# Transformer mixing layers and three FFNs with weights split in two parts

A Trainium2 kernel in raw Bass, and a series of changes to it. Each change is traced through the code, then its result is given.

The kernel keeps the residual `h` on chip and streams the projection weights as numbered granules through the three slots of `raw`. SP loads granule `n`, the Scalar engine's `hi` copies it into `w_hi`, and the Vector engine's `lo` or Pool's `lo_pool` writes the remainder into `w_lo`. The PE then multiplies three part products into the banks of `ps`. Besides `raw_in` for the loads, three counting semaphores order this ring: `hi_ready`, `lo_ready` and `products_done`, where a count of `n + 1` stands for granules 0 to `n`. Attention units, normalisations and gates run between the granules on the same in-order engine queues and have semaphores of their own.

## The inputs

The reference program's inputs, by name, type and shape:

~~~text
x: float32 [1, 256, 1024]
positions: int32 [1, 256]
norm_mix_g: float32 [1, 1024]
w_in: float32 [1, 1024, 3816]
idx_k_norm_g: float32 [1, 64]
q_a_norm_g: float32 [1, 256]
kv_a_norm_g: float32 [1, 128]
w_uq: float32 [1, 256, 8, 96]
w_uk: float32 [1, 128, 8, 64]
w_uv: float32 [1, 128, 8, 64]
w_branch_a: float32 [1, 512, 1024]
w_branch_b: float32 [1, 512, 1024]
w_out: float32 [1, 1024, 1024]
norm_ffn_g: float32 [1, 1024]
w_up: float32 [1, 1024, 5632]
conv_w: float32 [1, 3, 5632]
conv_b: float32 [1, 5632]
w_down: float32 [1, 2816, 1024]
norm_final_g: float32 [1024]
norm_mix_2: float32 [2, 1024]
norm_ffn_2: float32 [2, 1024]
hgrn_w_in_2: float32 [1, 1024, 4096]
hgrn_lb_logits_2: float32 [2, 1024]
hgrn_out_norm_2: float32 [1, 1024]
hgrn_w_out_2: float32 [1, 1024, 1024]
moba_w_in_2: float32 [1, 1024, 3072]
moba_w_out_2: float32 [1, 1024, 1024]
rel_bias_table_2: float32 [32, 8]
ffn_w13_2: float32 [2, 1024, 5632]
ffn_w2_2: float32 [2, 2816, 1024]
final_norm_2: float32 [1024]
~~~

## The kernel

This version passes the check below. Parts that the changes do not touch are left out, as marked.

~~~python
from contextlib import ExitStack
import concourse.bass as bass
import numpy as np
from concourse import mybir
F32 = mybir.dt.float32
F32R = mybir.dt.float32r
I32 = mybir.dt.int32
ALU = mybir.AluOpType
ACT = mybir.ActivationFunctionType
AX_X = mybir.AxisListType.X
P = 128
S = 256
TT = S // P
D = 1024
DC = D // P
NF = 2816
PAIRS = NF // 256
HEADS = 8
KV_HEADS = 2
HD = 64
TOPK = min(256, S // 4)
BQ = 96
MOBA_SCALE = 128 ** -0.5
EPS = 1e-6
NBUCKET = 32
BIAS_LEN = 384
C_AQ, C_AK, C_AV, C_IQ, C_IK, C_IW, C_CQ, C_CKV, C_KR, C_G, C_END = (
    0, 512, 640, 768, 1280, 1344, 1352, 1608, 1736, 1768, 3816)
C_QB = 768
MASKED = 1.0e38
TAKEN = -3.0e38
FAR = 1.0e30
V_MIX1, V_FFN1, V_MIX2, V_FFN2, V_OUT, V_LB, V_CQ, V_CKV = 0, 8, 16, 32, 48, 56, 72, 74
K_ID, K_REV, K_BUCKET, K_FREQ, K_END = 0, 128, 256, 256 + BIAS_LEN, 256 + BIAS_LEN + 24
LEVELS = [64, 32, 16, 8, 4, 2, 1]
# ... lines 36 to 56 left out
    def mark(name):
        at[name] = len(g)
    def token_blocks(name, layer, c0, c1):
        for c in range(c0, c1, 512):
            for k in (0, 4):
                g.append((name, layer, k, 4, c, min(512, c1 - c)))
    def feature_blocks(name, layer, c0, c1):
        for c in range(c0, c1, 256):
            g.append((name, layer, 0, DC, c, 256))
# ... lines 66 to 120 left out
def build(nc, a, out):
    granules, G = plan_granules()
    RING = 3
    GW = 2048
    ahead2 = {17: (9,), 18: (10,), 19: (11,), 20: (12,), 21: (13, 14), 23: (15,)}
    with ExitStack() as ctx:
        def sb(name, shape, dt=F32):
            return ctx.enter_context(nc.sbuf_tensor(name, shape, dt))
# ... lines 129 to 142 left out
        ps = ctx.enter_context(nc.psum_tensor("ps", [P, 8, 512], F32))
        bias_scratch = nc.dram_tensor("bias_scratch", (HEADS, BIAS_LEN), F32, kind="Internal").ap()
# ... lines 145 to 179 left out
        Q = region(0, HEADS, S)
        K = region(2048, HEADS, S)
        CUM = region(4096, HEADS, S)
        E = region(6144, 2, HEADS, S)
# ... lines 184 to 198 left out
        ssq6, var6, rstd6 = stat[:, 54:60], stat[:, 60:66], stat[:, 66:72]
        w_idx = stat[:, 72:88]
        top8 = stat[:, 88:104]
        rowmax = stat[:, 104:108]
        neg_max = stat[:, 108:112]
        row_sum = stat[:, 112:116]
        row_inv = stat[:, 116:120]
        lb = stat[:, 120:128]
        lb_rest = stat[:, 128:136]
        lb_tmp = stat[:, 136:152]
        minus_half = stat[:, 152:158]
        pos_col = stat[:, 158:160]
        trig = sb("trig", [P, 2, TT, 24])
        ang = sb("ang", [P, 4, TT * 24])
        pos_i = sb("pos_i", [P, TT], I32)
        table = sb("table", [NBUCKET + 1, HEADS])
        names = """small_in pos_in const_in gain_in table_in masks_in final_in final2_in bias_out bias_in out_done
            setup vrow_T vcol_done bias_ps bias_sb table_set trig_ready see_ready
            hi_ready lo_ready products_done
            ssq_ready var_ready rstd_ready xn_ready xt_done xhi_ready xlo_ready h_added h_final
            proj_copied gate_copied ssq6_ready var6_ready rstd6_ready c_scaled idx_ready qk_ready kr_ready
            group_done group_copied dots_done relu_done relu_used mask_ready qb_copied qb_ready kv_copied
            scores_done scores_used neg_ready exp_done prob_ready probT_done probT_copied pv_done o_copied
            ohi_ready olo_ready
            conv_first conv_step conv_done mo_lo ob_lo tile0_done yb_copied gate_sig b_gated gated hid_ready hhi_ready hlo_ready
            f_sig f_ready logf_done cum_ready q_ready e_ready e_exp x_ready pairs_done pairs_used
            cross_done cross_copied inp_copied og_copied o_done lb_ready
            mqk_copied mv_copied mo_hi dve_step act_step pool_step""".split()
        s = {n: ctx.enter_context(nc.semaphore(n)) for n in names}
        raw_in = [ctx.enter_context(nc.semaphore(f"raw_in{i}")) for i in range(RING)]
        x_in = [ctx.enter_context(nc.semaphore(f"x_in{i}")) for i in range(TT)]
        block = ctx.enter_context(nc.Block())
        def granule_views(n):
            name, layer, k0, kc, c0, cols = granules[n]
            dst = raw[:, n % RING, 0:kc * cols].rearrange("p (c n) -> p c n", c=kc)
            return dst, cols
        def turn_bank(k):
            return 4 if k in (2, 3, 5, 7) else 0
        def f32(ap):
            return ap.bitcast(F32)
        class Chain:
            def __init__(self, eng, sem):
                self.eng, self.sem, self.n = eng, sem, 0
            def __call__(self, ins):
                self.n += 1
                ins.then_inc(self.sem, 1)
                self.eng.wait_ge(self.sem, self.n)
        @block.sync
        def _(sp):
            def load(n, i=None, step=None):
                name, layer, k0, kc, c0, cols = granules[n]
                more = 0 if i is None else 6 * i
                w = a[name][layer]
                if name in ("w_uq", "w_uk", "w_uv"):
                    w = w.rearrange("r h d -> r (h d)")
                if i is None:
                    src = w[k0 * P:(k0 + kc) * P, c0:c0 + cols]
                elif step == "columns":
                    src = w[k0 * P:(k0 + kc) * P, bass.ds(sp.snap(i * 512 + c0), cols)]
                else:
                    src = w[bass.ds(sp.snap(i * 512 + k0 * P), kc * P), c0:c0 + cols]
                dst, _ = granule_views(n)
                src = src.rearrange("(c p) n -> p c n", p=P)
                if n >= RING:
                    sp.wait_ge(s["lo_ready"], more + (n - RING + 1))
                sp.dma_start(dst, src).then_inc(raw_in[n % RING], 16)
            def load_ffn(n0):
                for n in range(n0, n0 + 5):
                    load(n)
                with sp.Fori(0, 4) as i:
                    for j in range(6):
                        load(n0 + 5 + j, i, "columns" if j % 3 < 2 else "rows")
                for n in range(n0 + 29, n0 + 33):
                    load(n)
            for t in range(TT):
                sp.dma_start(h[:, t, :], a["x"][0, P * t:P * t + P, :]).then_inc(x_in[t], 16)
            for n in range(G["ffn0"]):
                load(n)
            load_ffn(G["ffn0"])
            for n in range(G["hf"], G["ffn1"]):
                load(n)
            load_ffn(G["ffn1"])
            for n in range(G["mq"], G["ffn2"]):
                load(n)
            load_ffn(G["ffn2"])
            sp.wait_ge(s["h_final"], 4)
            sp.dma_start(out[0].rearrange("(t p) d -> p t d", p=P), h[:, :, :]).then_inc(s["out_done"], 16)
            sp.wait_ge(s["out_done"], 16)
        @block.gpsimd
        def _(pool):
            then = Chain(pool, s["pool_step"])
            def power(src, dst, ready, n, signal):
                w = src.shape[1]
                pool.wait_ge(ready, n)
                pool.tensor_tensor(dst, src, minus_half[:, 0:w], ALU.pow).then_inc(signal, 1)
# ... lines 294 to 299 left out
            pool.wait_ge(s["setup"], 2)
            def inverse_rms(m):
                for t in range(TT):
                    c = 2 * m + t
                    power(var[:, c:c + 1], rstd[:, c:c + 1], s["var_ready"], c + 1, s["rstd_ready"])
            inverse_rms(0)
            power(var6, rstd6, s["var6_ready"], 1, s["rstd6_ready"])
            pool.wait_ge(s["trig_ready"], 1)
            pool.wait_ge(s["proj_copied"], 4)
            def rotate(x, heads, width, off, half, freq):
                v = x.rearrange("p t (h w) -> p t h w", w=width)
                x1, x2 = v[:, :, :, off:off + half], v[:, :, :, off + half:off + 2 * half]
                n = TT * heads * half
                t = [pool_tmp[:, i, 0:n].rearrange("p (t h w) -> p t h w", t=TT, w=half) for i in range(4)]
                cos = trig[:, 0, :, freq:freq + half].unsqueeze(2).broadcast_to((P, TT, heads, half))
                sin = trig[:, 1, :, freq:freq + half].unsqueeze(2).broadcast_to((P, TT, heads, half))
                pool.tensor_tensor(t[0], x1, cos, ALU.mult)
                pool.tensor_tensor(t[1], x2, sin, ALU.mult)
                pool.tensor_tensor(t[2], x1, sin, ALU.mult)
                then(pool.tensor_tensor(t[3], x2, cos, ALU.mult))
                pool.tensor_tensor(x1, t[0], t[1], ALU.subtract)
                return pool.tensor_tensor(x2, t[2], t[3], ALU.add)
            rotate(proj[:, :, C_AQ:C_AV], 10, HD, 0, 8, 0).then_inc(s["qk_ready"], 1)
            pool.wait_ge(s["qk_ready"], 1)
            rotate(proj[:, :, C_KR:C_G], 1, 32, 0, 16, 8).then_inc(s["kr_ready"], 1)
            def lo_pool(first, count):
                pool.wait_ge(s["lo_ready"], first)
                for n in range(first, first + count):
                    _, _, _, kc, _, cols = granules[n]
                    sl = slice(0, kc * cols)
                    pool.wait_ge(s["hi_ready"], n + 1)
                    pool.tensor_tensor(w_lo[:, n % RING, sl], raw[:, n % RING, sl], f32(w_hi[:, n % RING, sl]), ALU.subtract).then_inc(s["lo_ready"], 1)
            g0 = G["gate"]
            lo_pool(g0 + 1, 9)
            pool.wait_ge(s["yb_copied"], 2)
            pool.wait_ge(s["gate_sig"], 4)
            pool.tensor_tensor(gates[:, :, D:2 * D], y_b, gates[:, :, D:2 * D], ALU.mult).then_inc(s["b_gated"], 1)
            lo_pool(g0 + 10, 2)
            for m in range(1, 4):
                inverse_rms(m)
            pool.wait_ge(s["cum_ready"], 1)
            cum = CUM.rearrange("p h t -> p (h t)")
            for lv, b in enumerate(LEVELS):
                if lv >= 2:
                    pool.wait_ge(s["pairs_done"], 4 * lv)
                c = cum.rearrange("p (g w) -> p g w", w=2 * b)
                e = E[:, lv % 2].rearrange("p h t -> p (h t)").rearrange("p (g w) -> p g w", w=2 * b)
                mid = c[:, :, b - 1:b].broadcast_to((P, HEADS * S // (2 * b), b))
                pool.tensor_tensor(e[:, :, b:2 * b], c[:, :, b:2 * b], mid, ALU.subtract)
                pool.tensor_tensor(e[:, :, 0:b], mid, c[:, :, 0:b], ALU.subtract).then_inc(s["e_ready"], 1)
            pool.wait_ge(s["pairs_done"], 4 * len(LEVELS))
            e = E[:, len(LEVELS) % 2]
            pool.tensor_copy(e[:, :, P:S], CUM[:, :, P:S])
            pool.tensor_tensor(e[:, :, 0:P], CUM[:, :, P - 1:P].broadcast_to((P, HEADS, P)), CUM[:, :, 0:P],
                               ALU.subtract).then_inc(s["e_ready"], 1)
            for m in range(4, 7):
                inverse_rms(m)
            lo_pool(G["mq"] + 9, 7)
            for m in range(7, 9):
                inverse_rms(m)
        @block.scalar
        def _(act):
            then = Chain(act, s["act_step"])
            def hi(n, i=None):
                more, turns = (0, 0) if i is None else (6 * i, 32 * i)
                _, _, _, kc, _, cols = granules[n]
                act.wait_ge(raw_in[n % RING], turns + 16 * (n // RING + 1))
                if n >= RING:
                    act.wait_ge(s["products_done"], more + (n - RING + 1))
                act.activation(w_hi[:, n % RING, 0:kc * cols], raw[:, n % RING, 0:kc * cols], ACT.Copy).then_inc(s["hi_ready"], 1)
            def hi_of(*ns):
                for n in ns:
                    hi(n)
            def operand_hi(k, gain):
                for c in range(DC):
                    if c % 2 == 0:
                        act.wait_ge(s["xt_done"], 4 * k + c // 2 + 1)
                    act.activation(x_hi[:, c, :], ps[:, turn_bank(k) + c // 2, 256 * (c % 2):256 * (c % 2) + 256], ACT.Copy,
                                   scale=1.0 if gain is None else vcol[:, 0, gain + c:gain + c + 1]).then_inc(s["xhi_ready"], 1)
            def squares(m, sem, before):
                for t in range(TT):
                    act.wait_ge(sem, before + t + 1)
                    act.activation(xn[:, t, :], h[:, t, :], ACT.Square,
                                   accum_out=ssq[:, 2 * m + t:2 * m + t + 1]).then_inc(s["ssq_ready"], 1)
            def units(first, count, scale, psum_scores, copy_o, extra):
                def exps(u):
                    act.wait_ge(s["neg_ready"], u + 1)
                    for j in range(2):
                        src, dst = psum_scores(u, j)
                        ins = act.activation(dst, src, ACT.Exp, scale=scale(u),
                                             bias=neg_max[:, 2 * (u % 2) + j:2 * (u % 2) + j + 1],
                                             accum_out=row_sum[:, 2 * (u % 2) + j:2 * (u % 2) + j + 1])
                    ins.then_inc(s["exp_done"], 1)
                def output(u):
                    act.wait_ge(s["pv_done"], u + 1)
                    copy_o(u)
                if first == 0:
                    exps(first)
                for u in range(first, first + count):
                    if u + 1 < first + count:
                        exps(u + 1)
                    if u > first:
                        output(u - 1)
                    act.wait_ge(s["probT_done"], u + 1)
                    n, dst = prob_T_of(u)
                    act.activation(dst, ps[:, u % 2, 0:n], ACT.Copy).then_inc(s["probT_copied"], 1)
                    extra(u)
                output(first + count - 1)
            def prob_T_of(u):
                if u < 16:
                    return 512, prob_T[:, u % 2].rearrange("p a b c -> p (a b c)")
                n = 256 if (u - 16) % 2 == 0 else 512
                return n, probm_T[:, u % 2].rearrange("p a b c -> p (a b c)")[:, 0:n]
# ... lines 413 to 435 left out
            def copy_proj(b):
                c0, c1 = 512 * b, min(512 * b + 512, C_G)
                act.wait_ge(s["products_done"], 2 * b + 2)
                bank = 4 + 2 * (b % 2)
                act.activation(proj[:, :, c0:c1], ps[:, bank:bank + 2, 0:c1 - c0], ACT.Copy).then_inc(s["proj_copied"], 1)
# ... lines 441 to 463 left out
            def copy_gate(b, last, bank):
                act.wait_ge(s["products_done"], last + 1)
                act.activation(gates[:, :, 512 * b:512 * b + 512], ps[:, bank:bank + 2, :], ACT.Copy).then_inc(s["gate_copied"], 1)
            copy_gate(0, G["gate0"] + 1, 4)
            def group(n, dst, src, last=True, **kw):
                act.wait_ge(s["group_done"], n + 1)
                ins = act.activation(dst, src, ACT.Copy, **kw)
                if last:
                    ins.then_inc(s["group_copied"], 1)
# ... lines 473 to 483 left out
            for c in range(3):
                act.wait_ge(s["group_done"], 6 + c // 2)
                act.activation(hid_hi[:, c, :], ps[:, (5 + c // 2) % 2, 256 * (c % 2):256 * (c % 2) + 256], ACT.Copy,
                               scale=vcol[:, 0, V_CQ + c:V_CQ + c + 1]).then_inc(s["hhi_ready"], 1)
            group(7, kb_T[HD:BQ, :, :], ps[HD:BQ, 1, 0:S].unsqueeze(1).broadcast_to((BQ - HD, HEADS, S)))
            group(8, ka_T.rearrange("p a b -> p (a b)"), ps[0:HD, 0, :])
# ... lines 490 to 507 left out
            def scores1(u, j):
                return prob[:, u % 2, j, :], prob[:, u % 2, j, :]
            def copy_o1(u):
                t, j = u % 2, (u % 8) // 2
                dst = (hid_hi if u < 8 else o_T)[:, j, P * t:P * t + P]
                act.activation(dst, ps[:, 4 + u % 2, 0:P], ACT.Copy).then_inc(s["o_copied"], 1)
            bb, ba = G["branch_b"], G["branch_a"]
            def copy_yb(c):
                act.wait_ge(s["products_done"], bb + c + 1)
                act.activation(y_b[:, :, 512 * c:512 * c + 512], ps[:, 6:8, :], ACT.Copy).then_inc(s["yb_copied"], 1)
            def fill_work(u):
                if u < 2:
# ... lines 520 to 532 left out
            for b in range(4):
                act.activation(gates[:, :, 512 * b:512 * b + 512], gates[:, :, 512 * b:512 * b + 512],
                               ACT.Sigmoid).then_inc(s["gate_sig"], 1)
            hi_of(ba + 2, ba + 3, ba + 4)
            operand_hi(1, None)
# ... lines 538 to 543 left out
            def ffn(n0, f):
                def post(p, n_gate, i=None):
# ... lines 546 to 549 left out
                    if f == 0:
                        act.wait_ge(s["products_done"], done + (n_gate + 1))
                        for ft in range(4):
# ... lines 553 to 558 left out
                            act.activation(conv[:, par, ft, :], ps[:, 2 * par + ft // 2, 256 * (ft % 2):256 * (ft % 2) + 256],
                                           ACT.Identity, scale=last, bias=bias_c).then_inc(s["conv_first"], 1)
                        act.wait_ge(s["conv_done"], more + P0 + 1)
                        act.activation(act_g[:, par, :], conv[:, par, 0:2, :].rearrange("p a b -> p (a b)"), ACT.Silu).then_inc(s["gated"], 1)
                    else:
                        act.wait_ge(s["products_done"], done + (n_gate + 1))
                        act.activation(act_g[:, par, :], ps[:, 2 * par, :], ACT.Silu).then_inc(s["gated"], 1)
                def post_hi(p, i=None):
                    par = p % 2
                    P0 = PAIRS * f + p
                    more = 0 if i is None else 2 * i
                    act.wait_ge(s["hid_ready"], more + P0 + 1)
                    act.activation(hid_hi[:, 2 * par:2 * par + 2, :].rearrange("p a b -> p (a b)"), hid[:, par, :],
                                   ACT.Copy).then_inc(s["hhi_ready"], 1)
                hi(n0 + 3)
                post(0, n0)
# ... lines 575 to 594 left out
            def hi_next(n):
                if n < G["end"]:
                    hi(n)
# ... lines 598 to 617 left out
            def exp_level(lv):
                act.wait_ge(s["e_ready"], lv + 1)
                e = E[:, lv % 2].rearrange("p a b -> p (a b)")
                act.activation(e, e, ACT.Exp).then_inc(s["e_exp"], 1)
# ... lines 622 to 658 left out
            def copy_qk(i):
                n = nm + (0, 1, 4, 5, 6, 7, 10, 11)[i]
                act.wait_ge(s["products_done"], n + 1)
                dst = (km_T if i % 2 else qm_T)[:, 2 * (i // 2):2 * (i // 2) + 2, :].rearrange("p a b -> p (a b)")
                act.activation(dst, ps[:, 6 + i % 2, :], ACT.Copy, scale=1.0 if i % 2 else MOBA_SCALE).then_inc(s["mqk_copied"], 1)
            def copy_v(b):
                act.wait_ge(s["products_done"], nm + (4, 10)[b])
                bank = (4, 6)[b]
                act.activation(v_m[:, :, 512 * b:512 * b + 512], ps[:, bank:bank + 2, :], ACT.Copy).then_inc(s["mv_copied"], 1)
            def scores2(u, j):
                n = P if (u - 16) % 2 == 0 else S
                return ps[:, 2 + u % 2, n * j:n * j + n], probm[:, u % 2, j, 0:n]
# ... lines 671 to 676 left out
            def copy_o2(u):
                t, j = (u - 16) % 2, (u - 16) // 2
                dst = (hid_hi if j < 2 else x_hi)[:, 2 * j:2 * j + 2, P * t:P * t + P]
                act.activation(dst,
                               ps[:, 4 + u % 2, 0:256].rearrange("p (a b) -> p a b", a=2), ACT.Copy).then_inc(s["mo_hi"], 1)
# ... lines 682 to 711 left out
        def _(dve):
            then = Chain(dve, s["dve_step"])
            def lo(n, i=None):
                _, _, _, kc, _, cols = granules[n]
                sl = slice(0, kc * cols)
                dve.wait_ge(s["hi_ready"], (n + 1) if i is None else 6 * i + (n + 1))
                dve.tensor_tensor(w_lo[:, n % RING, sl], raw[:, n % RING, sl], f32(w_hi[:, n % RING, sl]), ALU.subtract).then_inc(s["lo_ready"], 1)
            def lo_of(*ns):
                for n in ns:
                    lo(n)
            def operand_lo(k, gain):
                for c in range(DC):
                    dve.wait_ge(s["xhi_ready"], DC * k + 2 * (c // 2) + 2)
                    dve.scalar_tensor_tensor(x_lo[:, c, :], ps[:, turn_bank(k) + c // 2, 256 * (c % 2):256 * (c % 2) + 256],
                                             1.0 if gain is None else vcol[:, 0, gain + c:gain + c + 1], f32(x_hi[:, c, :]),
                                             ALU.mult, ALU.subtract).then_inc(s["xlo_ready"], 1)
            def variance(m, t):
                c = 2 * m + t
                dve.wait_ge(s["ssq_ready"], c + 1)
                dve.tensor_scalar(var[:, c:c + 1], ssq[:, c:c + 1], 1.0 / D, EPS, ALU.mult, ALU.add).then_inc(s["var_ready"], 1)
            def normalize(m):
                for t in range(TT):
                    variance(m, t)
                for t in range(TT):
                    c = 2 * m + t
                    dve.wait_ge(s["rstd_ready"], c + 1)
                    dve.tensor_scalar(xn[:, t, :], h[:, t, :], rstd[:, c:c + 1], None, ALU.mult).then_inc(s["xn_ready"], 1)
            def add_down(n_last, f):
                for t in range(TT):
                    if t == 0:
                        dve.wait_ge(s["tile0_done"], f + 1)
                    else:
                        dve.wait_ge(s["products_done"], n_last + 1)
# ... lines 745 to 748 left out
            def add_out(n0, k, bank0, bank1, half0=2):
                dve.wait_ge(s["products_done"], n0 + half0)
                dve.tensor_tensor(h[:, :, 0:512], ps[:, bank0:bank0 + 2, :], h[:, :, 0:512], ALU.add)
                for t in range(TT):
                    if t == 0:
                        dve.wait_ge(s["tile0_done"], k + 1)
                    else:
                        dve.wait_ge(s["products_done"], n0 + 4)
                    dve.tensor_tensor(h[:, t, 512:D], ps[:, bank1 + t, :], h[:, t, 512:D], ALU.add).then_inc(s["h_added"], 1)
# ... lines 758 to 806 left out
            def rotate(x, heads, width, off, half, freq0, tmp):
                v = x.rearrange("p t (h w) -> p t h w", w=width)
                n = TT * heads * half
                t4 = [tmp[:, i, 0:n].rearrange("p (t h w) -> p t h w", t=TT, w=half) for i in range(4)]
                x1, x2 = v[:, :, :, off:off + half], v[:, :, :, off + half:off + 2 * half]
                cos = trig[:, 0, :, freq0:freq0 + half].unsqueeze(2).broadcast_to((P, TT, heads, half))
                sin = trig[:, 1, :, freq0:freq0 + half].unsqueeze(2).broadcast_to((P, TT, heads, half))
                dve.tensor_tensor(t4[0], x1, cos, ALU.mult)
                dve.tensor_tensor(t4[1], x2, sin, ALU.mult)
                dve.tensor_tensor(t4[2], x1, sin, ALU.mult)
                then(dve.tensor_tensor(t4[3], x2, cos, ALU.mult))
                dve.tensor_tensor(x1, t4[0], t4[1], ALU.subtract)
                return dve.tensor_tensor(x2, t4[2], t4[3], ALU.add)
# ... lines 820 to 822 left out
            for c in range(3):
                dve.wait_ge(s["hhi_ready"], 2 if c < 2 else 3)
                ins = dve.scalar_tensor_tensor(hid_lo[:, c, :], ps[:, (5 + c // 2) % 2, 256 * (c % 2):256 * (c % 2) + 256],
                                               vcol[:, 0, V_CQ + c:V_CQ + c + 1], f32(hid_hi[:, c, :]), ALU.mult, ALU.subtract)
                ins.then_inc(s["hlo_ready"], 1)
            for n in range(8):
                t, j = n // 4, n % 4
# ... lines 830 to 850 left out
            def choose_keys():
                then(dve.tensor_scalar(isc, isc, -2.0e38, None, ALU.is_le))
                then(dve.tensor_tensor(isc, isc, see, ALU.mult))
                then(dve.tensor_scalar(add_a, isc, -1.0, FAR, ALU.add, ALU.mult))
# ... lines 855 to 859 left out
            def maxima(u):
# ... lines 861 to 874 left out
                dve.tensor_scalar(neg_max[:, c:c + 2], rowmax[:, c:c + 2], -scale, None, ALU.mult).then_inc(s["neg_ready"], 1)
            def units(first, count, extra):
                if first == 0:
                    maxima(first)
                for u in range(first, first + count):
                    c = 2 * (u % 2)
                    dve.wait_ge(s["exp_done"], u + 1)
                    then(dve.reciprocal(row_inv[:, c:c + 2], row_sum[:, c:c + 2]))
                    for j in range(2):
                        if u < 16:
                            p = prob[:, u % 2, j, :]
                        else:
                            p = probm[:, u % 2, j, 0:(P if (u - 16) % 2 == 0 else S)]
                        ins = dve.tensor_scalar(p, p, row_inv[:, c + j:c + j + 1], None, ALU.mult)
                    ins.then_inc(s["prob_ready"], 1)
                    if u < TOPK // 8:
                        largest()
                    if u == TOPK // 8 - 1:
                        choose_keys()
                    if u + 1 < first + count:
                        maxima(u + 1)
                    extra(u)
            def latent_lo(u):
                t, j = u % 2, (u % 8) // 2
                dve.wait_ge(s["o_copied"], u + 1)
                dve.tensor_tensor(hid_lo[:, j, P * t:P * t + P], ps[:, 4 + u % 2, 0:P], f32(hid_hi[:, j, P * t:P * t + P]),
                                  ALU.subtract).then_inc(s["ob_lo"], 1)
            def fill_lo(u):
                if 1 <= u <= 8:
                    latent_lo(u - 1)
            units(0, 16, fill_lo)
            for c in range(0, 4, 2):
                dve.wait_ge(s["ohi_ready"], c // 2 + 1)
                dve.tensor_tensor(x_lo[:, c:c + 2, :], o_T[:, c:c + 2, :], f32(x_hi[:, c:c + 2, :]), ALU.subtract).then_inc(s["olo_ready"], 1)
            ba = G["branch_a"]
            gate_b = gates[:, :, D:2 * D]
            dve.wait_ge(s["gate_sig"], 4)
            for c in range(2):
                sl = slice(512 * c, 512 * c + 512)
                dve.wait_ge(s["products_done"], ba + c + 1)
                if c == 0:
                    then(dve.tensor_tensor(xn[:, :, sl], ps[:, 0:2, :], gates[:, :, sl], ALU.mult))
                    dve.wait_ge(s["b_gated"], 1)
                    dve.tensor_tensor(xn[:, :, sl], xn[:, :, sl], gate_b[:, :, sl], ALU.add)
                else:
                    then(dve.tensor_tensor(xn[:, :, sl], ps[:, 2:4, :], gates[:, :, sl], ALU.mult))
                    for t in range(TT):
                        dve.tensor_tensor(xn[:, t, sl], xn[:, t, sl], gate_b[:, t, sl], ALU.add).then_inc(s["xn_ready"], 1)
            operand_lo(1, None)
            dve.wait_ge(s["lo_ready"], ba + 4)
            lo(ba + 4)
            lo_of(ba + 5)
            f0 = G["ffn0"]
            lo_of(f0, f0 + 1)
            add_out(G["out"], 0, 4, 6)
            normalize(1)
            operand_lo(2, V_FFN1)
            lo_of(f0 + 2)
            def ffn(n0, f):
                def post(p, n_gate, i=None):
                    par = p % 2
                    P0 = PAIRS * f + p
                    more = 0 if i is None else 2 * i
                    done = 0 if i is None else 6 * i
                    if f == 0:
                        for ft in range(4):
                            col = 22 * (ft // 2) + 2 * p + ft % 2
                            first = 4 * p + ft + 1
                            both = 4 * p + 2 * (ft // 2) + 2
                            dve.wait_ge(s["conv_first"], both if i is None else 8 * i + both)
                            dst = conv[:, par, ft, :]
                            base = 256 * (ft % 2)
                            for tap in range(2):
                                back = 2 - tap
                                c = 44 * tap + col
# ... lines 950 to 952 left out
                                if tap == 0:
                                    ins.then_inc(s["conv_step"], 1)
                                    dve.wait_ge(s["conv_step"], first if i is None else 8 * i + first)
                        ins.then_inc(s["conv_done"], 1)
                        dve.wait_ge(s["gated"], more + P0 + 1)
                        dve.tensor_tensor(hid[:, par, :], act_g[:, par, :], conv[:, par, 2:4, :].rearrange("p a b -> p (a b)"),
                                          ALU.mult).then_inc(s["hid_ready"], 1)
                    else:
                        dve.wait_ge(s["products_done"], done + (n_gate + 2))
                        dve.wait_ge(s["gated"], more + P0 + 1)
                        dve.tensor_tensor(hid[:, par, :], act_g[:, par, :], ps[:, 2 * par + 1, :], ALU.mult).then_inc(s["hid_ready"], 1)
                def post_lo(p, i=None):
                    par = p % 2
                    first = 3 + PAIRS * f + p + 1
                    dve.wait_ge(s["hhi_ready"], first if i is None else 2 * i + first)
                    dve.tensor_tensor(hid_lo[:, 2 * par:2 * par + 2, :].rearrange("p a b -> p (a b)"), hid[:, par, :],
                                      f32(hid_hi[:, 2 * par:2 * par + 2, :].rearrange("p a b -> p (a b)")),
                                      ALU.subtract).then_inc(s["hlo_ready"], 1)
                lo(n0 + 3)
                post(0, n0)
# ... lines 973 to 993 left out
            def lo_next(n):
                if n < G["end"]:
                    lo(n)
# ... lines 997 to 1012 left out
            dve.tensor_tensor(lb_tmp[:, 0:8], lbl[0], lb, ALU.subtract)
            dve.tensor_tensor(lb_tmp[:, 8:16], lbl[1], lb, ALU.subtract).then_inc(s["lb_ready"], 1)
            dve.wait_ge(s["lb_ready"], 2)
            then(dve.tensor_tensor(lb_rest, lb_tmp[:, 0:8], lb_tmp[:, 8:16], ALU.add))
# ... lines 1017 to 1022 left out
            F = E[:, 0]
# ... lines 1024 to 1038 left out
            dve.wait_ge(s["masks_in"], 16)
            def choose(level, count):
                for j in range(4):
                    dve.wait_ge(s["pairs_done"], 4 * count + j + 1)
                    dst = pairs[:, j // 2, 4 * (j % 2):4 * (j % 2) + 4, :]
                    m = masks[:, level, :].unsqueeze(1).broadcast_to((P, 4, P))
# ... lines 1045 to 1069 left out
            operand_lo(4, V_OUT)
            no = G["hout"]
            lo_of(no + 3, no + 4, no + 5)
            add_out(no, 2, 4, 6)
            normalize(5)
            operand_lo(5, V_FFN2)
            lo(no + 6)
            ffn(G["ffn1"], 1)
            normalize(6)
            operand_lo(6, V_MIX2 + 8)
            nm = G["mq"]
            lo_of(nm + 2, nm + 3, nm + 4, nm + 5)
            maxima(16)
            lo_of(nm + 6, nm + 7, nm + 8)
            def output_lo(u):
                t, j = (u - 16) % 2, (u - 16) // 2
                dve.wait_ge(s["mo_hi"], u - 15)
                dst = slice(P * t, P * t + P)
                hi_part, lo_part = (hid_hi, hid_lo) if j < 2 else (x_hi, x_lo)
                dve.tensor_tensor(lo_part[:, 2 * j:2 * j + 2, dst], ps[:, 4 + u % 2, 0:256].rearrange("p (a b) -> p a b", a=2),
                                  f32(hi_part[:, 2 * j:2 * j + 2, dst]), ALU.subtract).then_inc(s["mo_lo"], 1)
            def fill_lo2(u):
                if u > 16:
                    output_lo(u - 1)
            units(16, 8, fill_lo2)
            output_lo(23)
            no = G["mout"]
            dve.wait_ge(s["lo_ready"], no + 4)
            lo_of(no + 4, no + 5)
            add_out(no, 4, 6, 2, half0=3)
            normalize(7)
            operand_lo(7, V_FFN2 + 8)
            lo(no + 6)
            ffn(G["ffn2"], 2)
            final_norm(8, "final2_in")
        @block.tensor
        def _(pe):
            parts = ((x_hi, w_hi), (x_hi, w_lo), (x_lo, w_hi))
            hid_parts = ((hid_hi, w_hi), (hid_hi, w_lo), (hid_lo, w_hi))
            def split_ready(n, i=None):
                pe.wait_ge(s["lo_ready"], (n + 1) if i is None else 6 * i + (n + 1))
            def token_product(n, chunks, bank, first, last, ops=parts, i=None, ready=None, part=None, by_tile=False):
                if part != 1:
                    split_ready(n, i)
                _, _, _, kc, _, cols = granules[n]
                wide = (cols + 511) // 512
                ks = {None: range(kc), 0: range(kc // 2), 1: range(kc // 2, kc)}[part]
                order = [(kk, t) for t in range(TT) for kk in ks] if by_tile else [(kk, t) for kk in ks for t in range(TT)]
                for kk, t in order:
                    if ready and t == 0:
                        ready(chunks + kk)
                    for c in range(wide):
                        w0 = kk * cols + 512 * c
                        n_c = min(512, cols - 512 * c)
                        for q, (x, w) in enumerate(ops):
                            ins = pe.matmul(ps[:, bank + 2 * c + t, 0:n_c], x[:, chunks + kk, P * t:P * t + P],
                                            w[:, n % RING, w0:w0 + n_c],
                                            start=(first and kk == 0 and q == 0), stop=(last and kk == kc - 1 and q == 2))
                    if by_tile and t == 0 and kk == kc - 1:
                        ins.then_inc(s["tile0_done"], 1)
                if part != 0:
                    ins.then_inc(s["products_done"], 1)
# ... lines 1132 to 1149 left out
            def operand_ready(k):
                return lambda c: pe.wait_ge(s["xlo_ready"], DC * k + c + 1)
# ... lines 1152 to 1172 left out
            def turn_group(pieces):
# ... lines 1174 to 1176 left out
                if n in (7, 8):
                    pe.wait_ge(s["hlo_ready"], 2 if n == 7 else 3)
                for i, piece in enumerate(pieces):
                    ins = pe.transpose(ps[0:piece.shape[1], n % 2, P * i:P * i + P], piece, ident)
# ... lines 1181 to 1233 left out
            pe.wait_ge(s["group_copied"], 15)
            def units(first, count, scores, values, sizes, extra):
                def score(u):
                    if u >= first + 2:
                        if u < 16:
                            pe.wait_ge(s["scores_used"], u - 1)
                        else:
                            pe.wait_ge(s["exp_done"], u - 1)
                    scores(u).then_inc(s["scores_done"], 1)
                def value(u):
                    pe.wait_ge(s["probT_copied"], u + 1)
                    if u >= first + 2:
                        if u < 10:
                            pe.wait_ge(s["ob_lo"], u - 1)
                        elif u < 16:
                            pe.wait_ge(s["o_copied"], u - 1)
                        else:
                            pe.wait_ge(s["mo_lo"], u - 17)
                    values(u).then_inc(s["pv_done"], 1)
                if first == 0:
                    score(first)
                for u in range(first, first + count):
                    if u + 1 < first + count:
                        score(u + 1)
                    if u > first:
                        value(u - 1)
                    pe.wait_ge(s["prob_ready"], u + 1)
                    if u >= first + 2:
                        pe.wait_ge(s["probT_copied"], u - 1)
                    buf, kt = sizes(u)
                    for j in range(2):
                        for k in range(kt):
                            ins = pe.transpose(ps[:, u % 2, P * (kt * j + k):P * (kt * j + k) + P], buf[:, u % 2, j, P * k:P * k + P], ident)
                    ins.then_inc(s["probT_done"], 1)
                    extra(u)
                value(first + count - 1)
# ... lines 1270 to 1286 left out
            def filler(u):
# ... lines 1288 to 1292 left out
                else:
                    if half == 0:
                        pe.wait_ge(s["gate_copied"] if r == 6 else s["yb_copied"], 4 if r == 6 else 1)
                        pe.wait_ge(s["ob_lo"], 8)
                    token_product(bb + r - 6, 0, 6, True, True, hid_parts, part=half)
            units(0, 16, scores1, values1, lambda u: (prob, TT), filler)
# ... lines 1299 to 1303 left out
            def out_product(n0, bank0, bank1, ready, done=0):
                for g in range(done, 4):
                    c, k = g // 2, g % 2
                    token_product(n0 + g, 4 * k, (bank0, bank1)[c], k == 0, k == 1, ready=ready if c == 0 else None, by_tile=(g == 3))
            out_product(G["out"], 4, 6, operand_ready(1))
            turn_xn(2)
            def ffn(n0, f, k_turn):
                def up(p, n, i=None, ready=None):
# ... lines 1312 to 1314 left out
                    if p >= 2:
                        pe.wait_ge(s["conv_done"] if f == 0 else s["hid_ready"], more + P0 - 1)
                    feature_product(n, 2 * par, i, ready)
                    feature_product(n + 1, 2 * par + 1, i)
                def down(p, n, i=None, last=False):
                    first = 3 + PAIRS * f + p + 1
                    pe.wait_ge(s["hlo_ready"], first if i is None else 2 * i + first)
                    token_product(n, 2 * (p % 2), 4, p == 0, last, hid_parts, i=i, by_tile=last)
                up(0, n0, ready=operand_ready(k_turn))
# ... lines 1324 to 1335 left out
            for j in range(8):
                feature_product(nf + j, j, ready=operand_ready(3) if j == 0 else None)
            def products(level, count):
                for j in range(4):
                    t = j // 2
                    if count == 0:
                        pe.wait_ge(s["f_sig"], 4)
                    else:
                        pe.wait_ge(s["pairs_used"], 4 * (count - 1) + j + 1)
                    for hh in range(4):
                        head = 4 * (j % 2) + hh
# ... lines 1347 to 1417 left out
            def filler2(u):
# ... lines 1419 to 1429 left out
                if u in (21, 22):
                    if u == 21:
                        pe.wait_ge(s["mqk_copied"], 8)
                        pe.wait_ge(s["mo_lo"], 4)
                    token_product(G["mout"], 0, 6, True, False, hid_parts, part=u - 21)
                if u == 23:
# ... lines 1436 to 1441 left out
            units(16, 8, scores2, values2, lambda u: (probm, 1 + (u - 16) % 2), filler2)
            pe.wait_ge(s["mo_lo"], 8)
            for c in range(2):
                token_product(G["mout"] + 2 + c, 4, (6, 2)[c], False, True, by_tile=(c == 1))
            turn_xn(7)
            ffn(G["ffn2"], 2, 7)
_INS = ["x", "positions", "norm_mix_g", "w_in", "idx_k_norm_g", "q_a_norm_g", "kv_a_norm_g", "w_uq", "w_uk", "w_uv",
# ... lines 1449 to 1451 left out
def kernel(**inputs):
# ... lines 1453 to 1460 left out
    for name, value in given.items():
        v = np.ascontiguousarray(value)
        arrays[f"in_{name}"] = v
        args[name] = nc.dram_tensor(f"in_{name}", v.shape, _mybir.dt.from_np(v.dtype), kind="ExternalInput").ap()
    out = nc.dram_tensor("out", (1, S, D), _mybir.dt.float32, kind="ExternalOutput").ap()
# ... lines 1466 to 1468 left out
~~~

## The check

Each version is built for the chip and then run in the instruction-level simulator with its race detector on. The run must end, and the outputs must be finite and agree with the reference within bounds. A version can fail by a data race (a PSUM bank conflict among them), a semaphore race, a deadlock, NaN or inf, wrong values, a read of memory that it has not written, or a refusal by the build. The simulator fills memory that was never written with NaN and refuses most reads of bytes that still belong to an earlier tile.

## Change 1, to the kernel above

This one passes the check and is taken as given; a later change starts from it.

~~~diff
--- before.py
+++ after.py
@@ -322,19 +322,6 @@
             rotate(proj[:, :, C_AQ:C_AV], 10, HD, 0, 8, 0).then_inc(s["qk_ready"], 1)
             pool.wait_ge(s["qk_ready"], 1)
             rotate(proj[:, :, C_KR:C_G], 1, 32, 0, 16, 8).then_inc(s["kr_ready"], 1)
-            def lo_pool(first, count):
-                pool.wait_ge(s["lo_ready"], first)
-                for n in range(first, first + count):
-                    _, _, _, kc, _, cols = granules[n]
-                    sl = slice(0, kc * cols)
-                    pool.wait_ge(s["hi_ready"], n + 1)
-                    pool.tensor_tensor(w_lo[:, n % RING, sl], raw[:, n % RING, sl], f32(w_hi[:, n % RING, sl]), ALU.subtract).then_inc(s["lo_ready"], 1)
-            g0 = G["gate"]
-            lo_pool(g0 + 1, 9)
-            pool.wait_ge(s["yb_copied"], 2)
-            pool.wait_ge(s["gate_sig"], 4)
-            pool.tensor_tensor(gates[:, :, D:2 * D], y_b, gates[:, :, D:2 * D], ALU.mult).then_inc(s["b_gated"], 1)
-            lo_pool(g0 + 10, 2)
             for m in range(1, 4):
                 inverse_rms(m)
             pool.wait_ge(s["cum_ready"], 1)
@@ -352,10 +339,7 @@
             pool.tensor_copy(e[:, :, P:S], CUM[:, :, P:S])
             pool.tensor_tensor(e[:, :, 0:P], CUM[:, :, P - 1:P].broadcast_to((P, HEADS, P)), CUM[:, :, 0:P],
                                ALU.subtract).then_inc(s["e_ready"], 1)
-            for m in range(4, 7):
-                inverse_rms(m)
-            lo_pool(G["mq"] + 9, 7)
-            for m in range(7, 9):
+            for m in range(4, 9):
                 inverse_rms(m)
         @block.scalar
         def _(act):
@@ -902,27 +886,32 @@
             def fill_lo(u):
                 if 1 <= u <= 8:
                     latent_lo(u - 1)
+                if u < 2:
+                    lo(g0 + 1 + u)
+                elif u % 2 == 0:
+                    lo(g0 + 2 + u // 2)
             units(0, 16, fill_lo)
             for c in range(0, 4, 2):
                 dve.wait_ge(s["ohi_ready"], c // 2 + 1)
                 dve.tensor_tensor(x_lo[:, c:c + 2, :], o_T[:, c:c + 2, :], f32(x_hi[:, c:c + 2, :]), ALU.subtract).then_inc(s["olo_ready"], 1)
             ba = G["branch_a"]
+            dve.wait_ge(s["yb_copied"], 2)
+            dve.wait_ge(s["gate_sig"], 4)
             gate_b = gates[:, :, D:2 * D]
-            dve.wait_ge(s["gate_sig"], 4)
+            then(dve.tensor_tensor(gate_b, y_b, gate_b, ALU.mult))
+            lo_of(ba + 2, ba + 3)
             for c in range(2):
                 sl = slice(512 * c, 512 * c + 512)
                 dve.wait_ge(s["products_done"], ba + c + 1)
                 if c == 0:
                     then(dve.tensor_tensor(xn[:, :, sl], ps[:, 0:2, :], gates[:, :, sl], ALU.mult))
-                    dve.wait_ge(s["b_gated"], 1)
                     dve.tensor_tensor(xn[:, :, sl], xn[:, :, sl], gate_b[:, :, sl], ALU.add)
                 else:
                     then(dve.tensor_tensor(xn[:, :, sl], ps[:, 2:4, :], gates[:, :, sl], ALU.mult))
                     for t in range(TT):
                         dve.tensor_tensor(xn[:, t, sl], xn[:, t, sl], gate_b[:, t, sl], ALU.add).then_inc(s["xn_ready"], 1)
+            lo_of(ba + 4)
             operand_lo(1, None)
-            dve.wait_ge(s["lo_ready"], ba + 4)
-            lo(ba + 4)
             lo_of(ba + 5)
             f0 = G["ffn0"]
             lo_of(f0, f0 + 1)
@@ -1091,10 +1080,10 @@
             def fill_lo2(u):
                 if u > 16:
                     output_lo(u - 1)
+                lo_of(*(nm + n for n in ahead2.get(u, ())))
             units(16, 8, fill_lo2)
             output_lo(23)
             no = G["mout"]
-            dve.wait_ge(s["lo_ready"], no + 4)
             lo_of(no + 4, no + 5)
             add_out(no, 4, 6, 2, half0=3)
             normalize(7)
~~~

## Change 2, to the kernel above

~~~diff
--- before.py
+++ after.py
@@ -1094,7 +1094,6 @@
             units(16, 8, fill_lo2)
             output_lo(23)
             no = G["mout"]
-            dve.wait_ge(s["lo_ready"], no + 4)
             lo_of(no + 4, no + 5)
             add_out(no, 4, 6, 2, half0=3)
             normalize(7)
~~~

The change removes the Vector engine's wait for `lo_ready` to reach `no + 4` before `lo_of(no + 4, no + 5)`, while `lo_pool` keeps the granules before them. Two things are to be checked: whether `lo_ready` increments from both engines land in granule order, and whether each `split_ready` wait and `raw` reload still implies that the granule it counts has been split.

`lo_pool(G["mq"] + 9, 7)` splits `nm + 9` to `nm + 15` on Pool, and the kernel's wait for `no + 4` makes `nm + 15` the granule `no + 3`. Each split of granule `n` is meant to bring `lo_ready` to `n + 1`. Now `lo(no + 4)` waits only for `hi_ready` at `no + 5`. That `hi` waits for `products_done` at `no + 2`, so for product `no + 1`, whose `split_ready` asks for `lo_ready` at `no + 2`. Pool's splits of `no + 2` and `no + 3` are on neither path, so increments from the two engines are unordered.

SP's `load(no + 5)` waits for `n - RING + 1`, which is `no + 3` and stands for Pool's split of `no + 2`. With `lo_ready` at `no + 2`, the Vector engine's increment for `no + 4` meets it instead. The DMA then overwrites `raw` slot `(no + 5) % 3`, the slot of `no + 2`, which Pool has yet to read. PE's `split_ready(no + 2)` can pass on the same wrong count. This is a semaphore race on `lo_ready`, and a chip is exposed to it too.

Verdict: it fails with a semaphore race.

Result: the version failed with a semaphore race.

~~~text
SemaphoreRace: DVE (I-2954) increments semaphore 120:lo_ready from 129 to 130 and is not ordered after SP (I-338)'s wait for it >= 128, which can be met by Pool (I-541) (incremented it to 128) and also by this update: on hardware the wait may pass after either.
~~~

## Change 3, on top of change 1

This one passes the check and is taken as given; later changes start from it.

~~~diff
--- before.py
+++ after.py
@@ -220,7 +220,7 @@
             group_done group_copied dots_done relu_done relu_used mask_ready qb_copied qb_ready kv_copied
             scores_done scores_used neg_ready exp_done prob_ready probT_done probT_copied pv_done o_copied
             ohi_ready olo_ready
-            conv_first conv_step conv_done mo_lo ob_lo tile0_done yb_copied gate_sig b_gated gated hid_ready hhi_ready hlo_ready
+            conv_first conv_step conv_done mo_lo ob_lo tile0_done yb_copied gate_sig gated hid_ready hhi_ready hlo_ready
             f_sig f_ready logf_done cum_ready q_ready e_ready e_exp x_ready pairs_done pairs_used
             cross_done cross_copied inp_copied og_copied o_done lb_ready
             mqk_copied mv_copied mo_hi dve_step act_step pool_step""".split()
~~~

## Change 4, on top of change 3

~~~diff
--- before.py
+++ after.py
@@ -910,8 +910,9 @@
                     then(dve.tensor_tensor(xn[:, :, sl], ps[:, 2:4, :], gates[:, :, sl], ALU.mult))
                     for t in range(TT):
                         dve.tensor_tensor(xn[:, t, sl], xn[:, t, sl], gate_b[:, t, sl], ALU.add).then_inc(s["xn_ready"], 1)
-            lo_of(ba + 4)
             operand_lo(1, None)
+            dve.wait_ge(s["lo_ready"], ba + 4)
+            lo(ba + 4)
             lo_of(ba + 5)
             f0 = G["ffn0"]
             lo_of(f0, f0 + 1)
~~~

The change moves `lo(ba + 4)` from before `operand_lo(1, None)` to after it and puts a wait for `lo_ready` to reach `ba + 4` in front. Two things are to be checked: whether the `lo` calls already issued bring `lo_ready` to `ba + 4`, and whether `xhi_ready` can reach the counts `operand_lo` needs while granule `ba + 4` is unsplit.

In the version it starts from, `fill_lo` issues `g0 + 1` to `g0 + 9` on the Vector engine, and `lo_of(ba + 2, ba + 3)` follows. The kernel above had `lo_pool(g0 + 10, 2)` behind its wait for `ba + 4`, so `g0 + 10` is `ba + 2` and the run has no gap. Each `lo` adds one, so `lo(ba + 3)` brings `lo_ready` to `ba + 4`. It stands ahead of the new wait on a queue that the Trainium skill's PSUM page calls strict FIFO, and the wait needs nothing later.

`operand_lo(1, None)` waits for `xhi_ready` from 10 to 16. The Scalar engine's `operand_hi(1, None)` supplies it directly after `hi_of(ba + 2, ba + 3, ba + 4)`. `hi(ba + 4)` needs product `ba + 1`, split as `g0 + 9` in unit 14, and its load needs `lo_ready` at `ba + 2`. Neither needs granule `ba + 4` split. The `xn_ready` increments also precede `operand_lo`. So `xhi_ready` arrives, then `lo(ba + 4)` finds its `hi`, and `lo(ba + 5)` still follows in order.

Verdict: it passes the check.

Result: the version passed the check.

## Change 5, on top of change 3

~~~diff
--- before.py
+++ after.py
@@ -1084,6 +1084,7 @@
             units(16, 8, fill_lo2)
             output_lo(23)
             no = G["mout"]
+            dve.wait_ge(s["lo_ready"], no + 4)
             lo_of(no + 4, no + 5)
             add_out(no, 4, 6, 2, half0=3)
             normalize(7)
~~~

The change adds a Vector engine wait for `lo_ready` to reach `no + 4` before `lo_of(no + 4, no + 5)`. Two things are to be checked: whether the `lo` calls that `fill_lo2` makes from `ahead2` cover every granule through `no + 3` before that wait, and whether `hi_ready` for `no + 4` and `no + 5` can arrive without later Vector engine work.

`ahead2` holds 9, 10, 11, 12, then 13 and 14, then 15, under the keys 17, 18, 19, 20, 21 and 23. All six keys lie in `units(16, 8, fill_lo2)`, so `nm + 9` to `nm + 15` are split once each, in order. The kernel above had `lo_pool(G["mq"] + 9, 7)` behind the same wait, which makes `nm + 15` equal `no + 3`. The split of `no + 3` brings `lo_ready` to `no + 4`. It is issued in unit 23 by the same engine, before `output_lo(23)`, so the new wait depends only on earlier work of its own queue.

`hi(no + 5)` needs product `no + 2`. PE issues that after `mo_lo` reaches 8: seven `output_lo` calls from units 17 to 23 and `output_lo(23)` make eight. Its `split_ready` wants `no + 3`, which is already counted. `hi(no + 4)` needs product `no + 1`, which comes before that. The loads of `no + 4` and `no + 5` wait for `lo_ready` at `no + 2` and `no + 3`, also counted. None of these waits on later Vector work, so both `hi_ready` counts arrive and both splits proceed.

Verdict: it passes the check.

Result: the version passed the check.
